# A change to a kernel

A Trainium2 kernel in raw Bass. Each change is traced through the code before it is run; then its result is given, and at the end why.

## The inputs

From the reference program:

~~~python
D_MODEL = 1024
BATCH = 1
SEQ = 256
DEPTH = 2
N_HEADS = 8
N_KV_HEADS = 2
HEAD_DIM = 64
GQA_GROUP = N_HEADS // N_KV_HEADS
WINDOW = 128
ATTN_BLOCK = WINDOW
Q_DIM = N_HEADS * HEAD_DIM
KV_DIM = N_KV_HEADS * HEAD_DIM
N_BUCKETS = 32
MAX_DISTANCE = 128
POOL_WINDOWS = (2, 4, 8, 16)
POOL_GROUPS = 4
POOL_GROUP_DIM = 128
POOL_DIM = POOL_GROUPS * POOL_GROUP_DIM
GMLP_CHUNK = 128
GMLP_GROUPS = 4
GMLP_DIM = 512
GMLP_GROUP_DIM = GMLP_DIM // GMLP_GROUPS
N_BRANCHES = 3
GATE_DIM = N_BRANCHES * D_MODEL
SPLIT_POINTS = (Q_DIM, Q_DIM + KV_DIM, Q_DIM + 2 * KV_DIM, Q_DIM + 2 * KV_DIM + POOL_DIM, Q_DIM + 2 * KV_DIM + POOL_DIM + GMLP_DIM, Q_DIM + 2 * KV_DIM + POOL_DIM + 2 * GMLP_DIM)
IN_DIM = Q_DIM + 2 * KV_DIM + POOL_DIM + 2 * GMLP_DIM + GATE_DIM
PEER_HEADS = 8
N_KEYS = 128
N_EXPERTS = N_KEYS * N_KEYS
PEER_TOPK = 16
PEER_QDIM = 256
PEER_HALF = PEER_QDIM // 2
PEER_BLOCK = 128
EPS = 1e-6
NEG_INF = -1e30
kernel_name = "hybrid_gated_swa_pool_gmlp_peer"
def setup_inputs(seed: int = 0) -> dict:
    key = jax.random.key(seed)
    ks = jax.random.split(key, 24)
    f32 = jnp.float32
    L, D = DEPTH, D_MODEL
    def nrm(k, shape, scale):
        return jax.random.normal(k, shape, f32) * scale
    return {
        "x": nrm(ks[0], (BATCH, SEQ, D), 1.0),
        "rel_bias": nrm(ks[1], (N_BUCKETS, N_HEADS), 0.5),
        "final_gain": 1.0 + nrm(ks[2], (D,), 0.02),
        "attn_norm_gain": 1.0 + nrm(ks[3], (L, D), 0.02),
        "w_in": nrm(ks[4], (L, D, IN_DIM), D ** -0.5),
        "b_gate": nrm(ks[5], (L, GATE_DIM), 0.02),
        "attn_sinks": nrm(ks[6], (L, N_HEADS), 0.5),
        "w_pool": nrm(ks[7], (L, POOL_GROUPS, POOL_GROUP_DIM, POOL_GROUP_DIM), POOL_GROUP_DIM ** -0.5),
        "pool_scale": 1.0 + nrm(ks[8], (L, POOL_DIM), 0.02),
        "gmlp_v_gain": 1.0 + nrm(ks[9], (L, GMLP_DIM), 0.02),
        "w_spatial": nrm(ks[10], (L, GMLP_GROUPS, GMLP_CHUNK, GMLP_CHUNK), GMLP_CHUNK ** -0.5),
        "b_spatial": 1.0 + nrm(ks[11], (L, GMLP_GROUPS, GMLP_CHUNK), 0.02),
        "w_branch_a": nrm(ks[12], (L, Q_DIM, D), Q_DIM ** -0.5),
        "w_branch_b": nrm(ks[13], (L, POOL_DIM, D), POOL_DIM ** -0.5),
        "w_branch_c": nrm(ks[14], (L, GMLP_DIM, D), GMLP_DIM ** -0.5),
        "w_out": nrm(ks[15], (L, D, D), D ** -0.5),
        "ffn_norm_gain": 1.0 + nrm(ks[16], (L, D), 0.02),
        "peer_w_query": nrm(ks[17], (L, D, PEER_HEADS * PEER_QDIM), D ** -0.5),
        "peer_sub_keys1": nrm(ks[18], (L, N_KEYS, PEER_HALF), PEER_HALF ** -0.5),
        "peer_sub_keys2": nrm(ks[19], (L, N_KEYS, PEER_HALF), PEER_HALF ** -0.5),
        "peer_expert_u": nrm(ks[20], (L, N_EXPERTS, D), D ** -0.5),
        "peer_expert_v": nrm(ks[21], (L, N_EXPERTS, D), PEER_HEADS ** -0.5),
    }
def setup_inputs(seed=0):
    import zlib
    import numpy as np
    out = dict(_drawn_inputs(seed))
    spreads = {}
    factors = {'final_gain': 2.777,
     'b_gate': 2.976,
     'attn_sinks': 4.851,
     'gmlp_v_gain': 3.179,
     'b_spatial': 2.674}
    for name, (base, spread) in spreads.items():
        noise = np.random.default_rng([zlib.crc32(name.encode()), seed]).standard_normal(out[name].shape)
        drawn = base * np.exp(spread * noise) if base else spread * noise
        out[name] = __import__('jax').numpy.asarray(drawn.astype(out[name].dtype))
    for name, factor in factors.items():
        out[name] = (out[name] * factor).astype(out[name].dtype)
    return out
~~~

## The kernel

This version passes the check below. Parts that the changes do not touch are left out, as marked.

~~~python
from contextlib import ExitStack
import numpy as np
import concourse.bass as bass
from concourse import mybir
F32 = mybir.dt.float32
F32R = mybir.dt.float32r
U32 = mybir.dt.uint32
ALU = mybir.AluOpType
ACT = mybir.ActivationFunctionType
AX = mybir.AxisListType
P = 128
D = 1024
KD = D // P
S = 256
TT = S // P
DEPTH = 2
HEADS, HD = 8, 64
QC = HEADS * HD // P
WINDOW = 128
BUCKETS, MAX_DIST = 32, 128
GROUPS = 4
POOL_WINDOWS = (2, 4, 8, 16)
PAD = 16
BR = 3
PH, TOPK, NK = 8, 16, 128
HALF_N = 512
EPS = 1e-6
NEG = -1e30
LOW = -3e38
TILE = 1024
RING = 4
STEPS = 4
BODY = 32
T_PARAM = 0
T_Q = T_PARAM + 2
T_K = T_Q + QC
T_V = T_K + 1
T_PZ = T_V + 1
T_GU = T_PZ + GROUPS
T_GV = T_GU + GROUPS
T_MIX = T_GV + 4
MIX_HALF = BR * 6
T_WO = T_MIX + 2 * MIX_HALF
T_WQ = T_WO + 8
T_PU = T_WQ + 2 * PH
PARKED = 44
HELD = 48
TAIL = 4
BESIDE = HELD + TAIL
EARLY = PARKED + BESIDE
T_HU = T_PU + PARKED
T_TU = T_HU + HELD
T_PV = T_TU + TAIL
T_MU = T_PV + EARLY
NT = T_PU + 2 * NK
assert T_PU % RING == 0 and PARKED % RING == 0 and HELD % RING == 0 and NK % RING == 0 and TAIL == RING == 4
MAIN = NK - EARLY
CHUNKS = 3
EXP_AT = 8
SEL_AT = 2
PER = BODY * CHUNKS // KD
assert PER * (S // 2 // BODY) == HELD and PER % RING == 0
HIS = NT - 2
LOP = T_HU + MAIN
LOV = BESIDE + NK
TERMS = ((0, 0), (0, 1), (1, 0))
C_SK = 0
C_WPOOL = C_SK + 2 * NK
C_WSP = C_WPOOL + GROUPS * P
C_AGAIN = C_WSP + GROUPS * P
C_FGAIN = C_AGAIN + KD
C_BGATE = C_FGAIN + KD
C_PSCALE = C_BGATE + BR * KD
C_VGAIN = C_PSCALE + GROUPS
C_SINK = C_VGAIN + GROUPS
C_BSP = C_SINK + HEADS
C_END = C_BSP + GROUPS * P
assert C_END <= 2 * TILE
K_ID = 0
K_IOTA = K_ID + P
K_CINV = K_IOTA + P
K_TRIL = K_CINV + GROUPS * S
K_OH = K_TRIL + P
NDIST = 2 * P + P - 1
K_END = K_OH + NDIST
PLAN = (
    [("h1T", "V")] * 4 + [("q", "A")] * 2 + [("kv", "A")] + [("lg0", "V")] * 2 + [("lg1", "V")] * 4
    + [("pz", "V")] * 2 + [("gu", "A")] * 2 + [("gv", "A")] * 2 + [("pT0", "A")] * 2 + [("pT1", "A")] * 4
    + [("attn", "A")] * 4 + [("gmlp", "V")] * 2 + [("pool", "V")] * 2
    + ([("gate", "A")] * 2 + [("branch", "V")] * 2) * (2 * BR)
    + [("wo", "V")] * 4 + [("h2T", "V")] * 4 + [("qq", "A")] * 8 + [("score", "A")] * 8 + [("sel", "A")] * 2
)
WO_ORDER = [(hf, 2 * half + kq) for half in range(2) for hf in range(2) for kq in range(2)]
NG = len(PLAN)
NBANK = 8
NGV = sum(who == "V" for _, who in PLAN)
NGA = NG - NGV
NCHAIN = 59
NSCAL = 14
def taken_before(group):
    return (sum(who == "V" for _, who in PLAN[:group]), sum(who == "A" for _, who in PLAN[:group]))
def bank_of(group):
    late = first("h2T")
    return group % NBANK if group < late else 4 + (group - late) % 4
def last_in_bank(group):
    if group >= first("h2T"):
        return group - 4 if group - 4 >= first("h2T") else None
    return group - NBANK if group >= NBANK else None
def first(name):
    return [n for n, _ in PLAN].index(name)
def program(nc, x_in, stream, consts_in, rel_in, fgain_in, out):
    ctx = ExitStack()
    with ctx:
        def sb(name, shape, dt=F32):
            return ctx.enter_context(nc.sbuf_tensor(name, shape, dt))
        def sem(name):
            return ctx.enter_context(nc.semaphore(name))
# ... lines 118 to 131 left out
        def part(*shape, dt=F32, at=None):
            n = int(np.prod(shape))
            a = used[0] if at is None else at
            if at is None:
                used[0] += n
            v = area[:, a:a + n]
            if dt != F32:
                v = v.bitcast(dt)
            if len(shape) == 1:
                return v
            names = [f"a{i}" for i in range(len(shape))]
            return v.rearrange(f"p ({' '.join(names)}) -> p {' '.join(names)}", **dict(zip(names[1:], shape[1:])))
        def halves_part(name, *shape):
            a = used[0]
            used[0] = a + 2 * int(np.prod(shape))
            return nc.alloc_sbuf_tensor_at(name, [P, 2, *shape], F32R, offset=area_base + 4 * a)
        gates_t = area[:, :].rearrange("p (e t) -> p e t", t=S)
        par = part(2 * TILE)
        bias_at = used[0]
        bias = part(HEADS, 2 * P)
# ... lines 152 to 157 left out
        lg1 = part(HEADS, 2 * P, at=hn_at)
        qT_at = used[0]
        qT = part(QC, S)
        kT = part(S)
        v_tok = part(TT, P)
        lg0 = part(HEADS, P)
        pT0 = part(HEADS, P)
        pT1 = part(HEADS * 2, P, at=bias_at)
# ... lines 166 to 171 left out
        uT = part(GROUPS, S)
        gv = part(TT, GROUPS * P)
# ... lines 174 to 182 left out
        row = part(TT, PH, 2, NK)
# ... lines 184 to 198 left out
        bank = [ctx.enter_context(nc.psum_tensor(f"bank{i}", [P, HALF_N], F32)) for i in range(NBANK)]
# ... lines 200 to 209 left out
        scratch = nc.dram_tensor("rel_scratch", (HEADS, P, NDIST), F32).ap()
        held = nc.dram_tensor("held_blocks", (EARLY, P, S), F32).ap()
        ident = ids[:, K_ID:K_ID + P]
# ... lines 213 to 239 left out
        groups_done = sem("groups_done")
        taken_v = sem("taken_v")
        taken_a = sem("taken_a")
# ... lines 243 to 262 left out
        coef_ready = sem("coef_ready")
# ... lines 264 to 267 left out
        NQ = S // 2
# ... lines 269 to 276 left out
            def load(n, s, l):
                sp.dma_start(ring[:, s, :], stream[bass.ds(l * NT + n, 1)].rearrange("a p c -> (a p) c"))\
                    .then_inc(loaded[s], 16)
# ... lines 280 to 298 left out
                def store(b, k):
                    sp.wait_ge(act_done, l * NK + b + 1)
                    sp.dma_start(held[bass.ds(b, 1)].rearrange("a p t -> (a p) t"), act[:, k, :])\
                        .then_inc(held_stored[k], 16)
                def load_behind(r, s):
                    sp.wait_ge(lo_pool, l * LOP + r * RING + (T_PU + s + 2))
                    load(r * RING + (T_PU + RING + s), s, l)
# ... lines 306 to 318 left out
                def reload(b, k):
                    sp.dma_start(act[:, k, :], held[bass.ds(b, 1)].rearrange("a p t -> (a p) t")).then_inc(held_loaded[k], 16)
                def load_v(r, s, more):
                    sp.wait_ge(lo_vector, l * LOV + r * RING + (BESIDE + s + 2))
                    load(r * RING + (T_PV + RING + s), s, l)
                    if more:
                        sp.wait_ge(coef_ready, l * NK + r * RING + (s + 1))
                        reload(r * RING + s, s % 2)
# ... lines 327 to 351 left out
        def _(pool):
            pool.memset(relx[BUCKETS:BUCKETS + 1, :], NEG).then_inc(rel_low, 1)
            pool.sem_inc(lo_pool, 1)
            pool.wait_ge(rel_low, 1)
            pool.wait_ge(rel_loaded, 32)
            pool.tensor_copy(relw.rearrange("p (h r) -> p h r", h=HEADS),
                             relx.unsqueeze(2).to_broadcast([BUCKETS + 1, HEADS, P // HEADS])).then_inc(rel_wide, 1)
            pool.wait_ge(rel_vector, 1)
            pool.wait_ge(loaded[RING - 1], 16)
            pool.dma_start(scratch.rearrange("h (r i) d -> (h r) i d", i=HEADS),
                           relv.unsqueeze(1).to_broadcast([P, HEADS, NDIST])).then_inc(rel_written, 16)
            pool.wait_ge(consts_loaded, 16)
            def subtract(s):
                pool.tensor_tensor(halves[:, s, 1, :], ring[:, s, :], halves[:, s, 0, :].bitcast(F32), ALU.subtract)\
                    .then_inc(lo_pool, 1)
            def low(n, s, l):
                pool.wait_ge(hi_done, l * HIS + n - 1)
                subtract(s)
            with pool.Fori(0, DEPTH) as l:
                pool.wait_ge(params_ready, l + 1)
                pool.sem_inc(lo_pool, 2)
                low(2, 2, l)
                low(3, 3, l)
                pool.wait_ge(maps_loaded, l * 16 + 16)
                for g in range(GROUPS):
                    i = pool.tensor_tensor(wsp[:, g, :], par[:, C_WSP + g * P:C_WSP + (g + 1) * P], tril, ALU.mult)
                i.then_inc(wsp_ready, 1)
                with pool.Fori(1, T_HU // RING) as r:
                    for s in range(RING):
                        low(r * RING + s, s, l)
                low(T_MU, 0, l)
                with pool.Fori(0, (MAIN - 1) // 2) as r:
                    low(r * 4 + (T_MU + 1), 1, l)
                    low(r * 4 + (T_MU + 3), 3, l)
                low(NT - 3, 1, l)
        @block.scalar
        def _(a):
            eps = stat[:, 15:16]
            one = stat[:, 12:13]
            def roots(base, wait):
                def squares(i):
                    wait(i)
                    hf, t = divmod(i, TT)
                    h = slice(hf * HALF_N, (hf + 1) * HALF_N)
                    a.activation(hn[:, t, h], x[:, t, h], ACT.Square, accum_out=stat[:, 6 * hf + t:6 * hf + t + 1])\
                        .then_inc(scal, 1)
# ... lines 398 to 400 left out
                a.wait_ge(scal, base + 3)
                a.activation(stat[:, 0:2], stat[:, 0:2], ACT.Identity, bias=eps, scale=1.0 / D).then_inc(scal, 1)
                squares(3)
                a.wait_ge(scal, base + 5)
# ... lines 405 to 410 left out
            with a.Fori(0, DEPTH) as l:
                g = [0]
                next_tile = [2]
                def high(n, s):
                    a.wait_ge(loaded[s], l * (16 * NT // RING) + (n - s) * (16 // RING) + 16)
                    a.activation(halves[:, s, 0, :], ring[:, s, :], ACT.Copy).then_inc(hi_done, 1)
                def high_up_to(last):
                    while next_tile[0] <= last:
                        n = next_tile[0]
                        if n >= RING:
                            a.wait_ge(tiles_used, l * NT + (n - RING + 1))
                        high(n, n % RING)
                        next_tile[0] += 1
                def group(name):
                    while PLAN[g[0]][1] != "A":
                        g[0] += 1
                    assert PLAN[g[0]][0] == name, (PLAN[g[0]], name)
                    a.wait_ge(groups_done, l * NG + (g[0] + 1))
                    g[0] += 1
                    return bank[bank_of(g[0] - 1)]
                def high_rows(name):
                    for c in range(4):
                        n, t = divmod(c, TT)
                        a.wait_ge(taken_v, l * NGV + taken_before(first(name) + c + 1)[0])
                        a.activation(hT[:, 0, 4 * n:4 * n + 4, t * P:(t + 1) * P], turned[:, c], ACT.Copy)\
                            .then_inc(hi_rows, 1)
                roots(l * NSCAL, lambda i: a.wait_ge(x_ready, l * 4 + (i + 1)))
                for n in range(2):
                    a.wait_ge(loaded[n], l * (16 * NT // RING) + 16)
                    a.activation(par[:, n * TILE:(n + 1) * TILE], ring[:, n, :], ACT.Copy).then_inc(scal, 1)
                a.wait_ge(scal, l * NSCAL + 7)
                a.sem_inc(params_ready, 1)
                high_up_to(RING - 1)
                high_rows("h1T")
                for n in range(2):
                    high_up_to(T_Q + 2 * n + 1 + 3)
                    b = group("q")
                    a.activation(qT[:, 2 * n:2 * n + 2, :], b[:, :].rearrange("p (c t) -> p c t", c=2), ACT.Copy)\
                        .then_inc(taken_a, 1)
                high_up_to(T_V + 3)
                b = group("kv")
                a.activation(kT, b[:, 0:S], ACT.Copy)
                a.activation(v_tok, b[:, S:].rearrange("p (t c) -> p t c", t=TT), ACT.Copy).then_inc(taken_a, 1)
                for blk, lg in ((0, lg0), (1, lg1)):
                    high_up_to(T_GU + 2 * blk)
                    a.wait_ge(max_ready, l * 2 + (blk + 1))
                    for h in range(HEADS):
                        a.activation(lg[:, h, :], lg[:, h, :], ACT.Exp, bias=small[:, blk * 32 + h:blk * 32 + h + 1],
                                     accum_out=small[:, blk * 32 + 16 + h:blk * 32 + 17 + h])
                    a.activation(small[:, blk * 32 + 24:blk * 32 + 32], small[:, blk * 32 + 8:blk * 32 + 16], ACT.Exp)\
                        .then_inc(exp_ready, 1)
                for n in range(2):
                    high_up_to(T_GU + 2 * n + 1 + 3)
                    b = group("gu")
                    a.activation(uT[:, 2 * n:2 * n + 2, :], b[:, :].rearrange("p (c t) -> p c t", c=2),
                                 ACT.Gelu_apprx_tanh).then_inc(taken_a, 1)
                for t in range(TT):
                    high_up_to(T_GV + 3 + 3)
                    b = group("gv")
                    a.activation(gv[:, t, :], b[:, :], ACT.Gelu_apprx_tanh).then_inc(taken_a, 1)
                a.wait_ge(taken_a, l * NGA + taken_before(first("pT0"))[1])
                for t in range(TT):
                    a.activation(attnT[:, 2 * t:2 * t + 2, :], gv[:, t, :].rearrange("p (c t) -> p c t", c=2), ACT.Square, accum_out=stat[:, 6 + t:7 + t])\
                        .then_inc(scal, 1)
                a.wait_ge(scal, l * NSCAL + 9)
                a.activation(stat[:, 8:10], stat[:, 6:8], ACT.Sqrt, bias=eps, scale=1.0 / (GROUPS * P))\
                    .then_inc(root_ready, 1)
                for n in range(2):
                    b = group("pT0")
                    a.activation(pT0[:, 4 * n:4 * n + 4, :], b[:, :].rearrange("p (c t) -> p c t", c=4), ACT.Copy)\
                        .then_inc(taken_a, 1)
                for n in range(4):
                    b = group("pT1")
                    a.activation(pT1[:, 4 * n:4 * n + 4, :], b[:, :].rearrange("p (c t) -> p c t", c=4), ACT.Copy)\
                        .then_inc(taken_a, 1)
                for c in range(QC):
                    b = group("attn")
                    a.activation(attnT[0:HD, c, :], b[0:HD, 0:S], ACT.Copy)
                    a.activation(attnT[HD:P, c, :], b[HD:P, S:], ACT.Copy).then_inc(taken_a, 1)
                for hf in range(2):
                    for br in range(BR):
                        if 3 * hf + br >= 2:
                            a.wait_ge(taken_v, l * NGV + taken_before(first("gate") + 4 * (3 * hf + br - 1))[0])
                        for n in range(2):
                            high_up_to(T_MIX + 6 * (3 * hf + br) + 2 * n + 1 + 3)
                            b = group("gate")
                            for c in range(2):
                                col = C_BGATE + br * KD + hf * 4 + 2 * n + c
                                i = a.activation(sig[:, (3 * hf + br) % 2, 2 * n + c, :], b[:, c * S:(c + 1) * S],
                                                 ACT.Sigmoid, bias=par[:, col:col + 1])
                            i.then_inc(taken_a, 1)
                high_up_to(T_WO + 7 + 3)
                roots(l * NSCAL + 9, lambda i: a.wait_ge(taken_v, l * NGV + taken_before(first("wo") + i + 1)[0]))
                high_rows("h2T")
                for h in range(PH):
                    high_up_to(T_WQ + 2 * h + 1 + 3)
                    b = group("qq")
                    a.activation(qqT[:, h], b[:, :].rearrange("p (c t) -> p c t", c=2), ACT.Copy).then_inc(taken_a, 1)
                for n in range(8):
                    b = group("score")
                    a.activation(row[:, n // 4, 2 * (n % 4):2 * (n % 4) + 2].rearrange("p h c k -> p (h c k)"),
                                 b[:, :], ACT.Copy).then_inc(taken_a, 1)
                def gelu(k):
                    a.activation(act[:, k, :], bank_u[k][:, 0:S], ACT.Gelu_apprx_tanh).then_inc(act_done, 1)
                def park(r, s):
                    a.wait_ge(tiles_used, l * NT + r * RING + (T_PU + s + 1))
                    a.wait_ge(held_stored[s % 2], l * (8 * (EARLY - 2)) + r * (8 * RING) + 16 * (s // 2 + 1))
                    gelu(s % 2)
                high_up_to(T_PU + RING - 1)
                a.activation(stat[:, 13:14], one, ACT.Gelu_apprx_tanh)
                def turn(r, s):
                    a.wait_ge(tiles_used, l * NT + r * RING + (T_PU + s + 1))
                    high(r * RING + (T_PU + RING + s), s)
                    park(r, s)
# ... lines 525 to 540 left out
                def hold(n, i):
                    a.wait_ge(tiles_used, l * NT + n + (T_HU + i + 1))
                    high(n + (T_HU + RING + i), i % RING)
                    a.wait_ge(held_stored[i % 2], l * (8 * (EARLY - 2)) + n * 8 + (8 * PARKED + 16 * (i // 2 + 1)))
                    gelu(i % 2)
                with a.Fori(0, NQ // BODY) as j:
                    def table(g4):
                        a.wait_ge(outer_done, l * NQ + j * BODY + (STEPS + 2 * (g4 + 1)))
                        a.activation(gates_t[:, :, bass.ds(j * (2 * BODY) + 4 * g4, 4)],
                                     bank_g[g4 % 2][:, :].rearrange("p (t e) -> p e t", t=4), ACT.Copy)\
                            .then_inc(table_ready, 1)
# ... lines 552 to 563 left out
                def main(p, s, block=None, last=False):
                    a.wait_ge(tiles_used, l * NT + p + (T_MU + 1))
                    if not last:
                        high(p + (T_MU + RING), s)
                    if block is not None:
                        k = 1 if s == 1 else 0
                        a.wait_ge(coef_ready, l * NK + block - 1)
                        gelu(k)
# ... lines 572 to 584 left out
        def _(v):
# ... lines 586 to 592 left out
            with v.Fori(0, DEPTH) as l:
                links = [1]
                def link(ins):
                    links[0] += 1
                    ins.then_inc(chain, 1)
                    v.wait_ge(chain, l * NCHAIN + links[0])
                g = [0]
                def group(name):
                    while PLAN[g[0]][1] != "V":
                        g[0] += 1
                    assert PLAN[g[0]][0] == name, (PLAN[g[0]], name)
                    v.wait_ge(groups_done, l * NG + (g[0] + 1))
                    g[0] += 1
                    return bank[bank_of(g[0] - 1)]
                def halve(halves, full):
                    link(v.tensor_copy(halves[0], full))
                    return v.tensor_tensor(halves[1], full, halves[0].bitcast(F32), ALU.subtract)
                def transposed(name, col):
                    for n in range(2):
# ... lines 612 to 617 left out
                        for t in range(TT):
                            v.wait_ge(hi_rows, l * 8 + (0 if name == "h1T" else 4) + 2 * n + t + 1)
                            hi, lo = (hT[:, c, 4 * n:4 * n + 4, t * P:(t + 1) * P] for c in range(2))
                            i = v.tensor_tensor(lo, turned[:, 2 * n + t], hi.bitcast(F32), ALU.subtract)
                        i.then_inc(scaled, 1)
                def rstd(n, at, to):
                    v.wait_ge(root_ready, l * 3 + n)
                    v.reciprocal(stat[:, to:to + 2], stat[:, at:at + 2]).then_inc(rstd_ready, 1)
                    v.wait_ge(rstd_ready, l * 3 + n)
                def diagonals():
                    for t in range(TT):
                        i = v.tensor_scalar(diag[:, t, :], ident, stat[:, 4 + t:5 + t], None, ALU.mult)
                    i.then_inc(diag_ready, 1)
# ... lines 631 to 635 left out
                for blk, lg, per in ((0, lg0, 4), (1, lg1, 2)):
                    for n in range(HEADS // per):
                        b = group(f"lg{blk}")
                        i = v.scalar_tensor_tensor(
                            lg[:, per * n:per * n + per, :], b[:, :].rearrange("p (h s) -> p h s", h=per), HD ** -0.5,
                            bias[:, per * n:per * n + per, (1 - blk) * P:], ALU.mult, ALU.add)
                        i.then_inc(taken_v, 1)
                    v.wait_ge(taken_v, l * NGV + (6 if blk == 0 else 10))
                    o = blk * 32
                    link(v.tensor_reduce(small[:, o:o + 8], lg, AX.X, ALU.max))
# ... lines 646 to 656 left out
                for blk, lg in ((0, lg0), (1, lg1)):
                    o = blk * 32
                    v.wait_ge(exp_ready, l * 2 + (blk + 1))
                    link(v.tensor_tensor(small[:, o + 16:o + 24], small[:, o + 16:o + 24], small[:, o + 24:o + 32], ALU.add))
                    link(v.reciprocal(small[:, o + 16:o + 24], small[:, o + 16:o + 24]))
                    v.tensor_tensor(lg, lg, small[:, o + 16:o + 24].unsqueeze(2).to_broadcast([P, HEADS, (blk + 1) * P]),
                                    ALU.mult).then_inc(probs_ready, 1)
                src = zp
                for n, w in enumerate(POOL_WINDOWS):
# ... lines 666 to 725 left out
                def then_search(ins):
                    links[0] += 1
                    ins.then_inc(chain, 1)
                    v.wait_ge(chain, l * NCHAIN + links[0])
                    v.memset(stat[:, 14:15], 0.0)
# ... lines 731 to 788 left out
                def low(n, s):
                    v.wait_ge(hi_done, l * HIS + n - 1)
                    v.tensor_tensor(halves[:, s, 1, :], ring[:, s, :], halves[:, s, 0, :].bitcast(F32), ALU.subtract)\
                        .then_inc(lo_vector, 1)
                with v.Fori(0, NQ // BODY) as j:
                    v.wait_ge(taken_a, l * NGA + NGA)
                    def onehots(q):
                        s = q % STEPS
                        v.wait_ge(outer_done, l * NQ + j * BODY + (q + 1))
                        for u in range(2):
                            key1, key2, weight = (selT[:, c, bass.ds(j * (2 * BODY) + (2 * q + u), 1)] for c in range(3))
                            v.tensor_scalar(onehot1[:, s, u, :], iota, key1, None, ALU.is_equal)
                            i = v.tensor_scalar(onehot2[:, s, u, :], iota, key2, weight, ALU.is_equal, ALU.mult)
                        i.then_inc(onehots_ready, 1)
# ... lines 803 to 852 left out
        def _(pe):
# ... lines 854 to 859 left out
            with pe.Fori(0, DEPTH) as l:
                g = [0]
                def group(name):
                    assert PLAN[g[0]][0] == name, (PLAN[g[0]], name)
                    prev = last_in_bank(g[0])
                    if prev is not None:
                        tv, ta = taken_before(prev + 1)
                        if PLAN[prev][1] == "V":
                            pe.wait_ge(taken_v, l * NGV + tv)
                        else:
                            pe.wait_ge(taken_a, l * NGA + ta)
                    g[0] += 1
                    return bank[bank_of(g[0] - 1)]
                def tile(n, k):
                    pe.wait_ge(lo_pool, l * LOP + n + 2)
                    return halves[:, n % RING].rearrange("p h (k c) -> p h k c", k=k)
                def product(o, stationary, moving, begin=True, end=True):
                    for n, (a, b) in enumerate(TERMS):
                        i = pe.matmul(o, stationary[a], moving[b], start=begin and n == 0, stop=end and n == len(TERMS) - 1)
                        first_of = i if n == 0 else first_of
                    return first_of, i
                def columns(n, o, second=None):
                    w = tile(n, KD)
                    for k in range(KD):
                        if second is not None and k == KD // 2:
                            pe.wait_ge(scaled, second)
                        one, i = product(o, (w[:, 0, k], w[:, 1, k]), (hT[:, 0, k], hT[:, 1, k]), k == 0, k == KD - 1)
                        if k == 0:
                            one.then_inc(tiles_used, 1)
                    return i
                def transpose_rows(name):
                    for n in range(2):
                        for t in range(TT):
                            b = group(name)
                            for k in range(4):
                                i = pe.matmul(b[:, k * P:(k + 1) * P], x[:, t, (4 * n + k) * P:(4 * n + k + 1) * P],
                                              diag[:, t, :], start=True, stop=True)
                            i.then_inc(groups_done, 1)
                pe.wait_ge(params_ready, l + 1)
                pe.sem_inc(tiles_used, 1)
                pe.wait_ge(diag_ready, l * 2 + 1)
                transpose_rows("h1T")
                pe.wait_ge(scaled, l * 4 + 1)
                for n in range(QC // 2):
                    b = group("q")
                    for c in range(2):
                        i = columns(T_Q + 2 * n + c, b[:, c * S:(c + 1) * S], l * 4 + 2 if n + c == 0 else None)
                    i.then_inc(groups_done, 1)
                b = group("kv")
                columns(T_K, b[:, 0:S])
                w = tile(T_V, KD)
                for t in range(TT):
                    for k in range(KD):
                        rows = [hT[:, c, k, t * P:(t + 1) * P] for c in range(2)]
                        one, i = product(b[:, S + t * P:S + (t + 1) * P], rows, (w[:, 0, k], w[:, 1, k]), k == 0, k == KD - 1)
                        if t == 0 and k == 0:
                            one.then_inc(tiles_used, 1)
                i.then_inc(groups_done, 1)
                pe.wait_ge(taken_a, l * NGA + 3)
                for blk, per in ((0, 4), (1, 2)):
                    width = (blk + 1) * P
                    for n in range(HEADS // per):
                        b = group(f"lg{blk}")
                        for u in range(per):
                            h = per * n + u
                            rows = slice(0, HD) if h < 4 else slice(HD, P)
                            i = pe.matmul(b[:, u * width:(u + 1) * width], qT[rows, h % 4, blk * P:(blk + 1) * P],
                                          kT[rows, 0:width], start=True, stop=True)
                        i.then_inc(groups_done, 1)
                for name, t0 in (("pz", T_PZ), ("gu", T_GU)):
                    for n in range(GROUPS // 2):
                        b = group(name)
                        for c in range(2):
                            i = columns(t0 + 2 * n + c, b[:, c * S:(c + 1) * S])
                        i.then_inc(groups_done, 1)
                b = [group("gv") for _ in range(TT)]
                for c in range(2):
                    for kh in range(2):
                        w = tile(T_GV + 2 * c + kh, 4)
                        for t in range(TT):
# ... lines 940 to 944 left out
                                    one.then_inc(tiles_used, 1)
                            if c == 1 and kh == 1:
                                i.then_inc(groups_done, 1)
                pe.wait_ge(probs_ready, l * 2 + 1)
                for n in range(2):
                    b = group("pT0")
                    for u in range(4):
                        i = pe.transpose(b[:, u * P:(u + 1) * P], lg0[:, 4 * n + u, :], ident)
                    i.then_inc(groups_done, 1)
                pe.wait_ge(probs_ready, l * 2 + 2)
                for n in range(4):
                    b = group("pT1")
                    for u in range(4):
                        i = pe.transpose(b[:, u * P:(u + 1) * P], lg1[:, 2 * n + u // 2, (u % 2) * P:(u % 2 + 1) * P], ident)
                    i.then_inc(groups_done, 1)
                pe.wait_ge(taken_a, l * NGA + taken_before(first("attn"))[1])
                for c in range(QC):
                    b = group("attn")
                    for u in range(2):
                        h = c + 4 * u
                        pe.matmul(b[:, u * S:u * S + P], v_tok[:, 0, :], pT0[:, h, :], start=True, stop=True)
                        for sblk in range(2):
                            i = pe.matmul(b[:, u * S + P:(u + 1) * S], v_tok[:, sblk, :], pT1[:, 2 * h + sblk, :],
                                          start=sblk == 0, stop=sblk == 1)
                    i.then_inc(groups_done, 1)
                pe.wait_ge(vhat_ready, l + 1)
                pe.wait_ge(wsp_ready, l + 1)
                for n in range(2):
                    b = group("gmlp")
                    for c in range(2):
                        gg = 2 * n + c
                        for t in range(TT):
                            i = pe.matmul(b[:, c * S + t * P:c * S + (t + 1) * P], gv[:, t, gg * P:(gg + 1) * P],
                                          wsp[:, gg, :], start=True, stop=True)
                    i.then_inc(groups_done, 1)
                pe.wait_ge(diff_ready, l + 1)
                for n in range(2):
                    b = group("pool")
                    for c in range(2):
                        gg = 2 * n + c
                        i = pe.matmul(b[:, c * S:(c + 1) * S], par[:, C_WPOOL + gg * P:C_WPOOL + (gg + 1) * P], dT[:, gg, :],
                                      start=True, stop=True)
                    i.then_inc(groups_done, 1)
                pe.wait_ge(taken_a, l * NGA + taken_before(first("gate"))[1])
                for hf in range(2):
                    for br, mixed in enumerate(mixed_h):
                        t0 = T_MIX + hf * MIX_HALF + br * 6
                        for n in range(2):
                            b = group("gate")
                            for c in range(2):
                                i = columns(t0 + 2 * n + c, b[:, c * S:(c + 1) * S])
                            i.then_inc(groups_done, 1)
                        if hf == 0:
                            pe.wait_ge(mixed_ready, l * BR + br + 1)
# ... lines 999 to 1044 left out
                def u_product(s, k, opens=False, chunks=range(KD)):
                    w = halves[:, s].rearrange("p h (k c) -> p h k c", k=KD)
                    for c in chunks:
                        one, i = product(bank_u[k][:, 0:S], (w[:, 0, c], w[:, 1, c]), (hT[:, 0, c], hT[:, 1, c]), c == 0,
                                         c == KD - 1)
                        if opens and c == 0:
                            one.then_inc(tiles_used, 1)
                    if chunks[-1] == KD - 1:
                        i.then_inc(tiles_used, 1)
                def v_product(b, s, k):
                    pe.wait_ge(lo_vector, l * LOV + b + (BESIDE + 2))
                    pe.wait_ge(coef_ready, l * NK + b + 1)
                    for t in range(TT):
                        for a, e in TERMS:
                            for hf in range(2):
                                i = pe.matmul(acc[2 * t + hf][:, :], coef[:, k, a, t * P:(t + 1) * P],
                                              halves[:, s, e, hf * HALF_N:(hf + 1) * HALF_N], start=False, stop=True,
                                              skip_group_check=True)
                    i.then_inc(tiles_used, 1)
# ... lines 1064 to 1069 left out
                def parked(r, s):
                    pe.wait_ge(lo_pool, l * LOP + r * RING + (T_PU + s + 2))
                    pe.wait_ge(act_done, l * NK + r * RING + (s - 1))
                    u_product(s, s % 2)
# ... lines 1074 to 1086 left out
                def held(n, i, chunks):
                    if 0 in chunks:
                        pe.wait_ge(lo_vector, l * LOV + n + (i + 2))
                        pe.wait_ge(act_done, l * NK + n + (PARKED + i - 1))
                    u_product(i % RING, i % 2, chunks=chunks)
# ... lines 1092 to 1109 left out
                def u_main(b, s, k):
                    pe.wait_ge(lo_pool, l * LOP + b + (T_HU - EARLY + 2))
                    pe.wait_ge(act_done, l * NK + b - 1)
                    u_product(s, k)
# ... lines 1114 to 1122 left out
def shape_constants():
    c = np.zeros((P, K_END), np.float32)
    c[:, K_ID:K_ID + P] = np.eye(P)
    c[:, K_IOTA:K_IOTA + P] = np.arange(P)
    for g, w in enumerate(POOL_WINDOWS):
        c[:, K_CINV + g * S:K_CINV + (g + 1) * S] = 1.0 / np.minimum(np.arange(1, S + 1), w)
    c[:, K_TRIL:K_TRIL + P] = np.triu(np.ones((P, P)))
    exact = BUCKETS // 2
    for j in range(NDIST):
        dist = 2 * P - 1 - j
        if dist >= WINDOW or dist < 0:
            b = BUCKETS
        elif dist < exact:
            b = dist
        else:
            b = min(BUCKETS - 1, exact + int(np.log(dist / exact) / np.log(MAX_DIST / exact) * (BUCKETS - exact)))
        c[b, K_OH + j] = 1.0
    return c
def lay_out(inp):
    w_in = inp["w_in"]
    n_q, n_kv = HEADS * HD, 2 * HD
    order = np.concatenate([np.r_[c * HD:(c + 1) * HD, (c + 4) * HD:(c + 5) * HD] for c in range(QC)])
    out = np.zeros((DEPTH, NT, P, TILE), np.float32)
    def cols(w, c0, n):
        return w[:, c0:c0 + n * P].reshape(KD, P, n, P).transpose(2, 1, 0, 3).reshape(n, P, TILE)
    for l in range(DEPTH):
        o, w = out[l], w_in[l]
        par = np.zeros((P, 2 * TILE), np.float32)
        par[:, C_SK:C_SK + NK] = inp["peer_sub_keys1"][l].T
        par[:, C_SK + NK:C_SK + 2 * NK] = inp["peer_sub_keys2"][l].T
        par[:, C_WPOOL:C_WPOOL + GROUPS * P] = inp["w_pool"][l].transpose(1, 0, 2).reshape(P, -1)
        par[:, C_WSP:C_WSP + GROUPS * P] = inp["w_spatial"][l].transpose(2, 0, 1).reshape(P, -1)
        for c, name, k in ((C_AGAIN, "attn_norm_gain", KD), (C_FGAIN, "ffn_norm_gain", KD), (C_BGATE, "b_gate", BR * KD),
                           (C_PSCALE, "pool_scale", GROUPS), (C_VGAIN, "gmlp_v_gain", GROUPS)):
            par[:, c:c + k] = inp[name][l].reshape(k, P).T
        par[:, C_SINK:C_SINK + HEADS] = inp["attn_sinks"][l][None]
        par[:, C_BSP:C_BSP + GROUPS * P] = inp["b_spatial"][l].reshape(1, -1)
        o[T_PARAM:T_Q] = par.reshape(P, 2, TILE).transpose(1, 0, 2)
        o[T_Q:T_K] = cols(w[:, order], 0, QC)
        o[T_K:T_PZ] = cols(w, n_q, 2)
        c0 = n_q + 2 * n_kv
        o[T_PZ:T_GU] = cols(w, c0, GROUPS)
        o[T_GU:T_GV] = cols(w, c0 + GROUPS * P, GROUPS)
        c0 += 2 * GROUPS * P
        o[T_GV:T_MIX] = w[:, c0:c0 + GROUPS * P].reshape(2, 4, P, 2, S).transpose(3, 0, 2, 1, 4).reshape(4, P, TILE)
        c0 += GROUPS * P
        branch = (inp["w_branch_a"][l][order], inp["w_branch_b"][l], inp["w_branch_c"][l])
        for hf in range(2):
            for br in range(BR):
                t0 = T_MIX + hf * MIX_HALF + br * 6
                o[t0:t0 + 4] = cols(w, c0 + br * D + hf * HALF_N, 4)
                wb = branch[br][:, hf * HALF_N:(hf + 1) * HALF_N]
                o[t0 + 4:t0 + 6] = wb.reshape(4, P, 2, S).transpose(2, 1, 0, 3).reshape(2, P, TILE)
        wo = inp["w_out"][l].reshape(4, 2, P, 2, HALF_N).transpose(3, 0, 2, 1, 4).reshape(2, 4, P, TILE)
        o[T_WO:T_WQ] = [wo[hf, kq] for hf, kq in WO_ORDER]
        o[T_WQ:T_PU] = cols(inp["peer_w_query"][l], 0, 2 * PH)
        u = inp["peer_expert_u"][l].reshape(NK, NK, KD, P)
        v = inp["peer_expert_v"][l].reshape(NK, NK, D)
        u = u.transpose(1, 3, 2, 0).reshape(NK, P, TILE)
        v = v.transpose(1, 0, 2)
        o[T_PU:T_PV] = u[:EARLY]
        o[T_PV:T_PV + 2] = v[EARLY - 2:EARLY]
        o[T_PV + 2:T_MU] = v[:EARLY - 2]
        o[T_MU] = u[EARLY]
        o[T_MU + 1:NT - 1:2] = u[EARLY + 1:]
        o[T_MU + 2:NT - 1:2] = v[EARLY:-1]
        o[NT - 1] = v[-1]
    return out.reshape(DEPTH * NT, P, TILE)
def kernel(**inputs):
    import concourse.bacc as bacc
    from concourse.bass_utils import run_bass_kernel_spmd
    inp = {k: np.ascontiguousarray(a) for k, a in inputs.items()}
    arrays = {
        "x": inp["x"],
        "stream": lay_out(inp),
        "consts": shape_constants(),
        "rel_bias": inp["rel_bias"],
        "final_gain": np.ascontiguousarray(np.broadcast_to(inp["final_gain"][None], (P, D))),
    }
    nc = bacc.Bacc("TRN2", target_bir_lowering=False, num_devices=1)
    args = [nc.dram_tensor(f"in_{n}", a.shape, mybir.dt.from_np(a.dtype), kind="ExternalInput").ap()
            for n, a in arrays.items()]
    out = nc.dram_tensor("out_y", (1, S, D), F32, kind="ExternalOutput").ap()
# ... lines 1206 to 1209 left out
~~~

## The check

Each version is built for the chip and then run in the instruction-level simulator with its race detector on. The run must end, and the outputs must be finite and agree with the reference within bounds. A version can fail by a data race, a semaphore race, a deadlock, NaN or inf, wrong values, a read of memory that it has not written, or a refusal by the build. The simulator fills memory that was never written with NaN and refuses most reads of bytes that still belong to an earlier tile.

## Change 1, to the kernel above

~~~diff
--- before.py
+++ after.py
@@ -16,6 +16,8 @@
 DEPTH = 2
 HEADS, HD = 8, 64
 QC = HEADS * HD // P
+ORDER = [0, 1, 4, 5, 2, 3, 6, 7]
+PLACE = [ORDER.index(h) for h in range(HEADS)]
 WINDOW = 128
 BUCKETS, MAX_DIST = 32, 128
 GROUPS = 4
@@ -32,13 +34,13 @@
 STEPS = 4
 BODY = 32
 T_PARAM = 0
-T_Q = T_PARAM + 2
-T_K = T_Q + QC
+T_K = T_PARAM + 2
 T_V = T_K + 1
-T_PZ = T_V + 1
-T_GU = T_PZ + GROUPS
-T_GV = T_GU + GROUPS
-T_MIX = T_GV + 4
+T_Q = T_V + 1
+T_PZ = T_Q + QC
+T_GV = T_PZ + GROUPS
+T_GU = T_GV + 4
+T_MIX = T_GU + GROUPS
 MIX_HALF = BR * 6
 T_WO = T_MIX + 2 * MIX_HALF
 T_WQ = T_WO + 8
@@ -84,8 +86,8 @@
 NDIST = 2 * P + P - 1
 K_END = K_OH + NDIST
 PLAN = (
-    [("h1T", "V")] * 4 + [("q", "A")] * 2 + [("kv", "A")] + [("lg0", "V")] * 2 + [("lg1", "V")] * 4
-    + [("pz", "V")] * 2 + [("gu", "A")] * 2 + [("gv", "A")] * 2 + [("pT0", "A")] * 2 + [("pT1", "A")] * 4
+    [("h1T", "V")] * 4 + [("kv", "A")] + [("q", "A")] * 2 + [("lg0", "V")] * 2 + [("lg1", "V")] * 4
+    + [("pz", "V")] * 2 + [("gv", "A")] * 2 + [("gu", "A")] * 2 + [("pT0", "A")] * 2 + [("pT1", "A")] * 4
     + [("attn", "A")] * 4 + [("gmlp", "V")] * 2 + [("pool", "V")] * 2
     + ([("gate", "A")] * 2 + [("branch", "V")] * 2) * (2 * BR)
     + [("wo", "V")] * 4 + [("h2T", "V")] * 4 + [("qq", "A")] * 8 + [("score", "A")] * 8 + [("sel", "A")] * 2
@@ -379,6 +381,7 @@
                 with pool.Fori(1, T_HU // RING) as r:
                     for s in range(RING):
                         low(r * RING + s, s, l)
+                pool.wait_ge(coef_ready, l * NK + EARLY)
                 low(T_MU, 0, l)
                 with pool.Fori(0, (MAIN - 1) // 2) as r:
                     low(r * 4 + (T_MU + 1), 1, l)
@@ -442,39 +445,39 @@
                 a.sem_inc(params_ready, 1)
                 high_up_to(RING - 1)
                 high_rows("h1T")
+                high_up_to(T_V + 3)
+                b = group("kv")
+                a.activation(kT, b[:, 0:S], ACT.Copy)
+                a.activation(v_tok, b[:, S:].rearrange("p (t c) -> p t c", t=TT), ACT.Copy).then_inc(taken_a, 1)
                 for n in range(2):
                     high_up_to(T_Q + 2 * n + 1 + 3)
                     b = group("q")
                     a.activation(qT[:, 2 * n:2 * n + 2, :], b[:, :].rearrange("p (c t) -> p c t", c=2), ACT.Copy)\
                         .then_inc(taken_a, 1)
-                high_up_to(T_V + 3)
-                b = group("kv")
-                a.activation(kT, b[:, 0:S], ACT.Copy)
-                a.activation(v_tok, b[:, S:].rearrange("p (t c) -> p t c", t=TT), ACT.Copy).then_inc(taken_a, 1)
                 for blk, lg in ((0, lg0), (1, lg1)):
-                    high_up_to(T_GU + 2 * blk)
+                    high_up_to(T_GV + 2 * blk)
                     a.wait_ge(max_ready, l * 2 + (blk + 1))
                     for h in range(HEADS):
                         a.activation(lg[:, h, :], lg[:, h, :], ACT.Exp, bias=small[:, blk * 32 + h:blk * 32 + h + 1],
                                      accum_out=small[:, blk * 32 + 16 + h:blk * 32 + 17 + h])
                     a.activation(small[:, blk * 32 + 24:blk * 32 + 32], small[:, blk * 32 + 8:blk * 32 + 16], ACT.Exp)\
                         .then_inc(exp_ready, 1)
-                for n in range(2):
-                    high_up_to(T_GU + 2 * n + 1 + 3)
-                    b = group("gu")
-                    a.activation(uT[:, 2 * n:2 * n + 2, :], b[:, :].rearrange("p (c t) -> p c t", c=2),
-                                 ACT.Gelu_apprx_tanh).then_inc(taken_a, 1)
                 for t in range(TT):
                     high_up_to(T_GV + 3 + 3)
                     b = group("gv")
                     a.activation(gv[:, t, :], b[:, :], ACT.Gelu_apprx_tanh).then_inc(taken_a, 1)
-                a.wait_ge(taken_a, l * NGA + taken_before(first("pT0"))[1])
+                a.wait_ge(taken_a, l * NGA + taken_before(first("gu"))[1])
                 for t in range(TT):
                     a.activation(attnT[:, 2 * t:2 * t + 2, :], gv[:, t, :].rearrange("p (c t) -> p c t", c=2), ACT.Square, accum_out=stat[:, 6 + t:7 + t])\
                         .then_inc(scal, 1)
                 a.wait_ge(scal, l * NSCAL + 9)
                 a.activation(stat[:, 8:10], stat[:, 6:8], ACT.Sqrt, bias=eps, scale=1.0 / (GROUPS * P))\
                     .then_inc(root_ready, 1)
+                for n in range(2):
+                    high_up_to(T_GU + 2 * n + 1 + 3)
+                    b = group("gu")
+                    a.activation(uT[:, 2 * n:2 * n + 2, :], b[:, :].rearrange("p (c t) -> p c t", c=2),
+                                 ACT.Gelu_apprx_tanh).then_inc(taken_a, 1)
                 for n in range(2):
                     b = group("pT0")
                     a.activation(pT0[:, 4 * n:4 * n + 4, :], b[:, :].rearrange("p (c t) -> p c t", c=4), ACT.Copy)\
@@ -636,9 +639,10 @@
                 for blk, lg, per in ((0, lg0, 4), (1, lg1, 2)):
                     for n in range(HEADS // per):
                         b = group(f"lg{blk}")
+                        at = slice(4 * n, 4 * n + 4) if blk == 0 else slice(PLACE[n], PLACE[n] + 3, 2)
                         i = v.scalar_tensor_tensor(
-                            lg[:, per * n:per * n + per, :], b[:, :].rearrange("p (h s) -> p h s", h=per), HD ** -0.5,
-                            bias[:, per * n:per * n + per, (1 - blk) * P:], ALU.mult, ALU.add)
+                            lg[:, at, :], b[:, :].rearrange("p (h s) -> p h s", h=per), HD ** -0.5,
+                            bias[:, at, (1 - blk) * P:], ALU.mult, ALU.add)
                         i.then_inc(taken_v, 1)
                     v.wait_ge(taken_v, l * NGV + (6 if blk == 0 else 10))
                     o = blk * 32
@@ -900,13 +904,8 @@
                 pe.wait_ge(diag_ready, l * 2 + 1)
                 transpose_rows("h1T")
                 pe.wait_ge(scaled, l * 4 + 1)
-                for n in range(QC // 2):
-                    b = group("q")
-                    for c in range(2):
-                        i = columns(T_Q + 2 * n + c, b[:, c * S:(c + 1) * S], l * 4 + 2 if n + c == 0 else None)
-                    i.then_inc(groups_done, 1)
                 b = group("kv")
-                columns(T_K, b[:, 0:S])
+                columns(T_K, b[:, 0:S], l * 4 + 2)
                 w = tile(T_V, KD)
                 for t in range(TT):
                     for k in range(KD):
@@ -915,23 +914,28 @@
                         if t == 0 and k == 0:
                             one.then_inc(tiles_used, 1)
                 i.then_inc(groups_done, 1)
-                pe.wait_ge(taken_a, l * NGA + 3)
+                for n in range(QC // 2):
+                    b = group("q")
+                    for c in range(2):
+                        i = columns(T_Q + 2 * n + c, b[:, c * S:(c + 1) * S])
+                    i.then_inc(groups_done, 1)
                 for blk, per in ((0, 4), (1, 2)):
                     width = (blk + 1) * P
                     for n in range(HEADS // per):
+                        if blk == 0:
+                            pe.wait_ge(taken_a, l * NGA + taken_before(first("q") + n + 1)[1])
                         b = group(f"lg{blk}")
                         for u in range(per):
-                            h = per * n + u
+                            h = ORDER[4 * n + u] if blk == 0 else n + 4 * u
                             rows = slice(0, HD) if h < 4 else slice(HD, P)
                             i = pe.matmul(b[:, u * width:(u + 1) * width], qT[rows, h % 4, blk * P:(blk + 1) * P],
                                           kT[rows, 0:width], start=True, stop=True)
                         i.then_inc(groups_done, 1)
-                for name, t0 in (("pz", T_PZ), ("gu", T_GU)):
-                    for n in range(GROUPS // 2):
-                        b = group(name)
-                        for c in range(2):
-                            i = columns(t0 + 2 * n + c, b[:, c * S:(c + 1) * S])
-                        i.then_inc(groups_done, 1)
+                for n in range(GROUPS // 2):
+                    b = group("pz")
+                    for c in range(2):
+                        i = columns(T_PZ + 2 * n + c, b[:, c * S:(c + 1) * S])
+                    i.then_inc(groups_done, 1)
                 b = [group("gv") for _ in range(TT)]
                 for c in range(2):
                     for kh in range(2):
@@ -945,6 +949,11 @@
                                     one.then_inc(tiles_used, 1)
                             if c == 1 and kh == 1:
                                 i.then_inc(groups_done, 1)
+                for n in range(GROUPS // 2):
+                    b = group("gu")
+                    for c in range(2):
+                        i = columns(T_GU + 2 * n + c, b[:, c * S:(c + 1) * S])
+                    i.then_inc(groups_done, 1)
                 pe.wait_ge(probs_ready, l * 2 + 1)
                 for n in range(2):
                     b = group("pT0")
@@ -955,16 +964,16 @@
                 for n in range(4):
                     b = group("pT1")
                     for u in range(4):
-                        i = pe.transpose(b[:, u * P:(u + 1) * P], lg1[:, 2 * n + u // 2, (u % 2) * P:(u % 2 + 1) * P], ident)
+                        i = pe.transpose(b[:, u * P:(u + 1) * P], lg1[:, PLACE[n + 4 * (u // 2)], (u % 2) * P:(u % 2 + 1) * P], ident)
                     i.then_inc(groups_done, 1)
-                pe.wait_ge(taken_a, l * NGA + taken_before(first("attn"))[1])
                 for c in range(QC):
+                    pe.wait_ge(taken_a, l * NGA + taken_before(first("pT1") + c + 1)[1])
                     b = group("attn")
                     for u in range(2):
                         h = c + 4 * u
-                        pe.matmul(b[:, u * S:u * S + P], v_tok[:, 0, :], pT0[:, h, :], start=True, stop=True)
+                        pe.matmul(b[:, u * S:u * S + P], v_tok[:, 0, :], pT0[:, PLACE[h], :], start=True, stop=True)
                         for sblk in range(2):
-                            i = pe.matmul(b[:, u * S + P:(u + 1) * S], v_tok[:, sblk, :], pT1[:, 2 * h + sblk, :],
+                            i = pe.matmul(b[:, u * S + P:(u + 1) * S], v_tok[:, sblk, :], pT1[:, 4 * c + 2 * u + sblk, :],
                                           start=sblk == 0, stop=sblk == 1)
                     i.then_inc(groups_done, 1)
                 pe.wait_ge(vhat_ready, l + 1)
@@ -1155,16 +1164,16 @@
         for c, name, k in ((C_AGAIN, "attn_norm_gain", KD), (C_FGAIN, "ffn_norm_gain", KD), (C_BGATE, "b_gate", BR * KD),
                            (C_PSCALE, "pool_scale", GROUPS), (C_VGAIN, "gmlp_v_gain", GROUPS)):
             par[:, c:c + k] = inp[name][l].reshape(k, P).T
-        par[:, C_SINK:C_SINK + HEADS] = inp["attn_sinks"][l][None]
+        par[:, C_SINK:C_SINK + HEADS] = inp["attn_sinks"][l][ORDER][None]
         par[:, C_BSP:C_BSP + GROUPS * P] = inp["b_spatial"][l].reshape(1, -1)
-        o[T_PARAM:T_Q] = par.reshape(P, 2, TILE).transpose(1, 0, 2)
-        o[T_Q:T_K] = cols(w[:, order], 0, QC)
-        o[T_K:T_PZ] = cols(w, n_q, 2)
+        o[T_PARAM:T_K] = par.reshape(P, 2, TILE).transpose(1, 0, 2)
+        o[T_Q:T_PZ] = cols(w[:, order], 0, QC)
+        o[T_K:T_Q] = cols(w, n_q, 2)
         c0 = n_q + 2 * n_kv
-        o[T_PZ:T_GU] = cols(w, c0, GROUPS)
-        o[T_GU:T_GV] = cols(w, c0 + GROUPS * P, GROUPS)
+        o[T_PZ:T_GV] = cols(w, c0, GROUPS)
+        o[T_GU:T_MIX] = cols(w, c0 + GROUPS * P, GROUPS)
         c0 += 2 * GROUPS * P
-        o[T_GV:T_MIX] = w[:, c0:c0 + GROUPS * P].reshape(2, 4, P, 2, S).transpose(3, 0, 2, 1, 4).reshape(4, P, TILE)
+        o[T_GV:T_GU] = w[:, c0:c0 + GROUPS * P].reshape(2, 4, P, 2, S).transpose(3, 0, 2, 1, 4).reshape(4, P, TILE)
         c0 += GROUPS * P
         branch = (inp["w_branch_a"][l][order], inp["w_branch_b"][l], inp["w_branch_c"][l])
         for hf in range(2):
@@ -1196,7 +1205,7 @@
         "x": inp["x"],
         "stream": lay_out(inp),
         "consts": shape_constants(),
-        "rel_bias": inp["rel_bias"],
+        "rel_bias": np.ascontiguousarray(inp["rel_bias"][:, ORDER]),
         "final_gain": np.ascontiguousarray(np.broadcast_to(inp["final_gain"][None], (P, D))),
     }
     nc = bacc.Bacc("TRN2", target_bir_lowering=False, num_devices=1)
~~~

### Trace

1. Hunks in order.
- `ORDER`, `PLACE`: PLACE = [0,1,4,5,2,3,6,7], equal to ORDER.
- Stream tiles: T_K=2, T_V=3, T_Q=4..7, T_PZ=8, T_GV=12, T_GU=16, T_MIX=20 as before.
- PLAN: h1T 0-3, kv 4, q 5-6, lg0 7-8, lg1 9-12, pz 13-14, gv 15-16, gu 17-18, pT0 19-20, pT1 21-24, attn 25-28; bank = group % 8.
- Pool: new wait on `coef_ready` before `low(T_MU, 0, l)`.
- Scalar: kv before q, gv before gu, new `high_up_to` limits, `taken_a` wait at first("gu").
- Vector: slice `at` on `lg` and `bias`.
- PE: kv first, per-group `taken_a` waits, head map for lg0, lg1, pT1, attn; gu after gv.
- Host: tile ranges, sinks and `rel_bias` permuted by ORDER.
`gated`, `kernel`, `roots`, `transposed` are partly left out and are not guessed at.

2. Head maps. qT chunk c holds head c in rows 0:64 and head c+4 in rows 64:128. lg0 group n, column block u, holds `ORDER[4n+u]` and goes to slot 4n+u: slot j is head ORDER[j]. lg1 group n holds heads n and n+4; `at` is slice(0,3,2), (1,4,2), (4,7,2), (5,8,2), slots {0,2},{1,3},{4,6},{5,7}. PLACE[0],PLACE[4] = 0,2; PLACE[3],PLACE[7] = 5,7. Bias and sinks carry ORDER too. pT1 slot 4n+u is head n+4*(u//2), block u%2; attn reads `4 * c + 2 * u + sblk`, head c+4u, block sblk. `pT0[:, PLACE[h], :]` is head h. The indices agree.

3. Host ranges: `o[T_K:T_Q]` 2 tiles, `o[T_Q:T_PZ]` 4, `o[T_PZ:T_GV]` 4, `o[T_GV:T_GU]` 4, `o[T_GU:T_MIX]` 4; shapes fit.

4. Ring. `tiles_used` starts each layer at l*NT+1 in code shown, and tile n's first matmul adds one, so tile n started gives n. `high(n)` needs n-3, tile n-4+1 started, so tile n-4 is finished in matmul order. `high_up_to(6)` needs tile 3 started; kv needs highs 2, 3 only. `high_up_to(8)` before q0 needs tile 5; `high_up_to(10)` needs tile 7, whose high is already done. `high_up_to(12)` needs tile 9: PE passes lg0 (taken_a 2, 3 are issued earlier), lg1, pz0. `high_up_to(14)` needs tile 11. pz groups 13, 14 wait on groups 5, 6. `high_up_to(18)` needs tile 15; gv waits on groups 7, 8 from Vector. `high_up_to(20)` needs tile 17, `high_up_to(22)` tile 19; gu waits on groups 9, 10. The max reductions precede the `exp_ready` waits on Vector. No cycle forms here.

5. `taken_a` counts. Groups of "A": kv 1, q 2-3, gv 4-5, gu 6-7, pT0 8-9, pT1 10-13. lg0 n=0 waits taken_before(6)[1] = 2: kT and chunks 0,1, heads 0,1,4,5 use h%4 in {0,1}. n=1 waits 3: chunks 2,3. lg1 follows that wait. The Square waits taken_before(17)[1] = 5, both gv. attn c waits 10+c, which covers pT1 group c and pT0. Vector's 6 and 10 still match four h1T, two lg0, four lg1.

6. Aliasing: `pT1` lies at `bias_at`. With attn c starting after pT1 group c only, later pT1 copies write slots 4(c+1).. onward, disjoint from the slots read. Vector's bias reads precede `probs_ready`, which PE waits on before any transpose. The Square now writes `attnT` earlier, and `scal` l*NSCAL+9 completes it before the attn copies. The address of `attnT` is not printed.

7. `scaled` second wait: `columns(T_K, b[:, 0:S], l * 4 + 2)` places it at k=4 of the first product, so V and Q follow it on PE.

8. Pool wait: l*NK+96. `coef_ready` counts one per block; the first 96 blocks run through `load_v` and `v_product(b)`, which depend on `lo_vector`, not `lo_pool`. The next `low(T_MU, 0, l)` waits on `hi_done` for a tile loaded after those v tiles in the ring, so the wait asks for little more than the ring already forces. At l=1 the value is 224 of 256. It adds order only.

9. PSUM use of the lg matmuls. The operands are `qT[rows, ...]` and `kT[rows, 0:width]` with `rows = slice(0, HD) if h < 4 else slice(HD, P)`, a contraction of 64 partitions starting at 0 or at 64. The Trainium skill, page "TensorE: Matmul & The Clock Gate", states that the row tile position follows the operands' start partition and that matmuls in distinct row groups run concurrently. Before the change each bank had one row tile: lg0 group 0 heads 0-3 (rows 0:64), group 1 heads 4-7 (rows 64:128); lg1 pairs (0,1),(2,3),(4,5),(6,7), never mixed.

10. After the change, lg0 group 7, bank 7: u=0,1 are heads 0,1 at rows 0:64, columns 0:256; u=2,3 are heads 4,5 at rows 64:128, columns 256:512. All outputs span 128 partitions, all four quadrants. Is anything between u=1 and u=2? The only wait, `pe.wait_ge(taken_a, ...)`, stands before the group; `i.then_inc(groups_done, 1)` is on the last matmul only. Group 8, bank 0, repeats this with heads 2,3 and 6,7. Each lg1 group, banks 1-4, has head n at rows 0:64 in columns 0:256 followed at once by head n+4 at rows 64:128 in columns 256:512.

11. The Trainium skill, page "PSUM — Partial Sum Buffer", states that different row tiles may not access one bank at the same time, that software must synchronise them, and that two such TensorE writes into one bank and quadrant raised the collision error at four or more columns. Disjoint columns do not help, since the guard is by bank and quadrant. These matmuls write 128 or 256 columns. The code is raw Bass, with no automatic edge, and in-order start does not keep the two writes apart in time. This is a bank conflict in layer 0.

12. attn matmuls use `v_tok[:, sblk, :]` and pT tiles over 128 partitions, a single full tile; the start flags per column range are unchanged, and each group closes before the next `start=True` in that bank.

13. Operands: the stepped `lg[:, at, :]` and `bias[:, at, ...]` are SBUF patterns from partition 0 with a later-dim step inside the row; one PSUM input per Vector instruction.

14. Weighing. Index maps, counts and ring waits close. The unordered pair of row tiles in bank 7 at group 7 arises on every schedule and comes before anything depending on unprinted lines. Some doubt remains on whether the detector models TensorE row tiles. The forecast is a data race, a PSUM bank conflict between the matmuls for heads 1 and 4 in the first lg0 group.

Verdict before the run: it fails with a data race (chance of passing: 35 in 100).

### Result

The version failed with a data race.

~~~text
PsumBankConflict: PSUM bank conflict (core 0): PE WRITE(bank7) and the earlier PE WRITE(bank7) both use PSUM bank 7, partitions 0-31, and nothing orders them: the earlier instruction is PE instruction #187 and engine PE is only synchronized with PE instructions through #137. PSUM collision: two Tensor Engine matmuls from different row tiles (stationary operands at SBUF partitions 0 and 64, tiling mode 64x128) write the same PSUM bank quadrant (partitions 0-127 and 0-127) without ordering. The PE array runs different row tiles of one tiling mode concurrently; on trn2 this is NRT error 1004 (PSUM_COLLISION) at 4 or more fp32 columns per matmul and silently wrong sums at 1-2 columns.
Prior Instruction I-5271 :  PE Matmult out=[dt.float32@bank7_set+128:[[512, 128], [1, 128]]] in=[dt.float32@area_set+18560:[[32768, 64], [1, 128]], dt.float32@area_set+17792:[[32768, 64], [1, 128]]] start_tensor_calc=True stop_tensor_calc=True tile_size=(64, 128) tile_position=(0, 0) 
Current Instruction I-5272 :  PE Matmult out=[dt.float32@bank7_set+256:[[512, 128], [1, 128]]] in=[dt.float32@area_set+2115712:[[32768, 64], [1, 128]], dt.float32@area_set+2114688:[[32768, 64], [1, 128]]] start_tensor_calc=True stop_tensor_calc=True tile_size=(64, 128) tile_position=(64, 0) 
~~~

## Trying a fix

Steps 10 and 11 of the trace found this fault. I-5271 is head 1 at bank7+128, stationary operand from partition 0. I-5272 is head 4 at bank7+256, from partition 64. PE is synchronized only through #137, so #187 is uncovered. Bank 0 and the lg1 banks repeat the mixture.

~~~diff
--- before.py
+++ after.py
@@ -241,4 +241,5 @@
         hi_rows = sem("hi_rows")
         groups_done = sem("groups_done")
+        lg_half = sem("lg_half")
         taken_v = sem("taken_v")
         taken_a = sem("taken_a")
@@ -640,5 +641,5 @@
                     for n in range(HEADS // per):
                         b = group(f"lg{blk}")
-                        at = slice(4 * n, 4 * n + 4) if blk == 0 else slice(PLACE[n], PLACE[n] + 3, 2)
+                        at = slice(per * n, per * n + per)
                         i = v.scalar_tensor_tensor(
                             lg[:, at, :], b[:, :].rearrange("p (h s) -> p h s", h=per), HD ** -0.5,
@@ -927,5 +928,8 @@
                         b = group(f"lg{blk}")
                         for u in range(per):
-                            h = ORDER[4 * n + u] if blk == 0 else n + 4 * u
+                            if blk == 0 and u == 2:
+                                i.then_inc(lg_half, 1)
+                                pe.wait_ge(lg_half, l * 2 + (n + 1))
+                            h = ORDER[per * n + u]
                             rows = slice(0, HD) if h < 4 else slice(HD, P)
                             i = pe.matmul(b[:, u * width:(u + 1) * width], qT[rows, h % 4, blk * P:(blk + 1) * P],
~~~

In lg0 the wait on head 1 or 3 orders the second row tile; lg_half rises twice a layer, matching l * 2 + (n + 1). Each lg1 bank now holds one row tile: heads 0,1, then 4,5, 2,3 and 6,7, in slots that PLACE, bias and sinks already follow. No cycle is added. The main risk is a fault hidden so far, such as the earlier Square into attnT, whose address is not printed, or the Pool wait. Chance of passing: 77 in 100.

The patched version passed the check.

The run confirms that the lg0 wait and the lg1 regrouping together remove the reported conflict, though neither was run alone, and the patched version was not run on a chip. The patch cures the fault. It gives up the overlap of the two row tiles inside each lg0 group and the lg1 pairing of heads n and n+4. The kv-first order, the per-group `taken_a` waits and `ORDER` stay.

## Why change 1 failed

The rule comes from the Trainium skill's page "PSUM — Partial Sum Buffer": matmuls from different row tiles of one tiling mode must not write one bank and quadrant without synchronisation, even at disjoint columns.

Before the change, `h = per * n + u` protected these lines: each group held only heads below 4 or only heads from 4 up.

A chip would be harmed too: the page measures the collision error at four or more fp32 columns per matmul, and these matmuls write 128 or 256.

The trace in hindsight. Steps 10 and 11 decided it, and they hold.

One phrase in step 14 is false: "comes before anything depending on unprinted lines". Before group 7, PE waits on `diag_ready` and `scaled`, which rest on the partly left-out `roots` and `transposed`.

Step 8's account of the first 96 blocks rested on left-out loop lines, and step 4's start value l*NT+1 did so for layer 1. The result settles step 14's doubt: the detector does model TensorE row tiles. The patched version keeps the pool wait and the earlier Square into `attnT`, and it passed, so neither fails the check.

To carry over. When a change alters which matmuls share a PSUM bank and their contraction is narrower than 128 partitions, list the operand start partition of every matmul in each bank. Two different row tiles of one tiling mode in one bank and quadrant need a semaphore wait or an explicit drain between them, or separate banks.
